# A change to a kernel

A Trainium2 kernel in raw Bass. Each change is traced through the code before it is run; then its result is given, and at the end why.

## The inputs

From the reference program:

~~~python
D_MODEL = 1024
BATCH = 1
SEQ = 256
DEPTH = 2
GRID_W = 64
N_MIXERS = 2
NA_HEADS = 16
NA_HEAD_DIM = D_MODEL // NA_HEADS
NA_KH = 8
NA_KW = 16
DA_HEADS = 8
DA_HEAD_DIM = D_MODEL // (2 * DA_HEADS)
Q_BLOCK = 128
T5_BUCKETS = 32
T5_MAX_DIST = 128
D_FF = 2816
CONV_WIDTH = 3
PLE_DIM = 256
N_NORMS = 5
N_A_LAYERS = (DEPTH + 1) // 2
N_B_LAYERS = DEPTH // 2
EPS = 1e-6
DEPTH_2 = 1
HG_HEADS = 4
HG_KDIM = 128
HG_VDIM = 128
HG_FDIM = HG_HEADS * HG_KDIM
HG_WIDTH = HG_HEADS * HG_VDIM
CHUNK = 64
MLA_HEADS = 4
Q_LORA = 256
KV_LORA = 128
NOPE_DIM = 128
ROPE_DIM = 64
V_DIM = 128
QK_DIM = NOPE_DIM + ROPE_DIM
MLA_WIDTH = MLA_HEADS * V_DIM
QBLOCK = 128
ROPE_THETA = 10000.0
MIX_WIDTH = HG_WIDTH + MLA_WIDTH
IN_SIZES = (HG_FDIM, HG_FDIM, HG_WIDTH, HG_WIDTH, Q_LORA, KV_LORA, ROPE_DIM)
IN_WIDTH = sum(IN_SIZES)
_drawn_inputs = setup_inputs
def setup_inputs(seed=0):
    out = dict(first_inputs(seed))
    for name, value in second_inputs(seed + 1).items():
        if name != "x":
            out[name + "_2"] = value
    return out
def setup_inputs(seed=0):
    import zlib
    import numpy as np
    out = dict(_drawn_inputs(seed))
    spreads = {}
    factors = {'ffn_conv_b': 3.507,
     'ln_ffn1_2': 8.0,
     'ln_mix_2': 6.291,
     'hg_out_norm_2': 26.36,
     'q_a_norm_2': 8.0,
     'kv_a_norm_2': 24.4,
     'ln_ffn2_2': 27.742,
     'ln_ple_2': 64.0,
     'ln_final_2': 8.238,
     'p_2': 3.441,
     'w_ple_gate_2': 5.162,
     'w_ple_proj_2': 3.444}
    for name, (base, spread) in spreads.items():
        noise = np.random.default_rng([zlib.crc32(name.encode()), seed]).standard_normal(out[name].shape)
        drawn = base * np.exp(spread * noise) if base else spread * noise
        out[name] = __import__('jax').numpy.asarray(drawn.astype(out[name].dtype))
    for name, factor in factors.items():
        out[name] = (out[name] * factor).astype(out[name].dtype)
    return out
~~~

## The kernel

This version passes the check below. Parts that the changes do not touch are left out, as marked.

~~~python
from contextlib import ExitStack
import math
import numpy as np
import concourse.bass as bass
from concourse import mybir
ALU = mybir.AluOpType
ACT = mybir.ActivationFunctionType
F32 = mybir.dt.float32
F32R = mybir.dt.float32r
I32 = mybir.dt.int32
AX = mybir.AxisListType
P = 128
S = 256
T = S // P
D = 1024
KT = D // P
BANK = 512
F = 2816
FT = F // P
FB = 256
STEPS = F // FB
EPS = 1e-6
NEG = -1e30
SLAB = 2048
RAW = 3
RING = 5
WORK = 4
NA_HEADS, NA_DIM = 16, 64
NA_ROWS, NA_W, RPB_H, RPB_W = 4, 64, 15, 31
DA_HEADS = 8
LAMBDA_INIT = 0.8 - 0.6 * math.exp(-0.3)
BUCKET_LO = [0, 1, 2, 3, 4, 5, 6, 7, 8, 12, 16, 23, 32, 46, 64, 91, S]
HG_HEADS, HG_DIM = 4, 128
HGW = HG_HEADS * HG_DIM
MLA_HEADS, NOPE, ROPE, VD = 4, 128, 64, 128
QK = NOPE + ROPE
# ... lines 37 to 42 stand in the diff
G_QA, G_SUBLN, N_VEC = 80, 83, 84
N_EARLY = 56
N_CONV = 3 * FT + FT
EARLY_UP = FT - 4
COLUMN_SLABS = {0: [0, 1, 4, 5, 8, 9, 10, 11], 3: [2, 3, 4, 5, 8, 9, 10, 11]}
VALUE_SLABS = {0: [2, 6], 3: [0, 6]}
BANK_ORDER = {0: "c0 c1 c2 c3 taps v0.0 v0.1 T0 c4 V0 T1 c5 V1 c6 c7 v1.0 v1.1 T2 V2 T3 c8 V3 c9 c10 o0 c11 c12 c13"
                 " c14 T4 c15 V4 T5 V5 T6 T7 V6 V7 o1",
              3: "v0.0 n1 v0.1 c0 c1 c2 c3 c4 c5 c6 T0 c7 V0 T1 v1.0 V1 v1.1 T2 V2 T3 c8 V3 c9 c10 o0 c11 c12 c13"
                 " c14 T4 c15 V4 T5 V5 T6 T7 V6 V7 o1"}
def plan(w):
    slabs = []
    G = {}
    H = {}
    B = {}
    count = {"g": 0, "h": 0, "used": 0, "down": 0, "acc": 0, "x": 0}
    evacuations, FREE = [0] * WORK, []
    ev = []
    E = {}
    cols = [0, 0]
    X = {}
    ACC = {}
    def stage(name, groups, steps=()):
        G[name] = count["g"]
        for i in range(groups):
            if i in steps:
                FREE.append(("split", count["h"] + max(n for n, at in enumerate(steps) if at == i) + 1))
            else:
                evacuations[count["g"] % WORK] += 1
                FREE.append(("read", evacuations[count["g"] % WORK]))
            count["g"] += 1
        count["h"] += len(steps)
# ... lines 75 to 108 left out
    for ph, kind in enumerate(PHASES):
# ... lines 110 to 116 left out
        if kind in ("na", "da"):
# ... lines 118 to 137 left out
            for i in range(12):
                if i in COLUMN_SLABS[ph]:
                    n = COLUMN_SLABS[ph].index(i)
# ... lines 141 to 147 left out
        elif kind in ("ffn", "glu"):
# ... lines 149 to 160 left out
            B[f"tiles{ph}"] = (0, FT, 2 * FT, 3 * FT)[(1, 4, 6, 8).index(ph)]
# ... lines 162 to 176 left out
        else:
# ... lines 178 to 184 left out
            norm_stage(ph, 1)
            for t in range(T):
                normalized(f"hg.{t}")
            stage("hf0", 1)
            stage("c1", 1)
            stage("hf1", 1)
            for c0, n, bank in ((4 * HGW, QLORA + KVLORA + ROPE, "c1"), (HGW, HGW, "hf1")):
                for kh in range(2):
                    n_slab(win, kh, c0, n, "used" if kh == 0 else ("bank", G[bank]))
            stage("m", 2, (0, 1) * 3)
            stage("hq0", 1)
            t_slab(win, 0, G["hq0"])
            stage("q", 4)
            add(w["w_q_up_2"][0].rearrange("(k p) n -> p k n", p=P), 2, MLA_HEADS * QK, ("bank", G["q"] + 3))
            stage("kn", 2)
            stage("vm", 2)
            add(w["w_kv_up_2"][0].rearrange("(k p) n -> p k n", p=P), 1, MLA_HEADS * (NOPE + VD),
                ("bank", G["vm"] + 1))
            stage("hq1", 1)
            t_slab(win, 256, G["hq1"])
            stage("qt", 4)
            stage("cum", 2)
            stage("kt", 2)
            stage("hi", 2)
            for kh in range(2):
                n_slab(win, kh, 2 * HGW, HGW, "used" if kh == 0 else ("bank", G["hi"] + 1))
            for kh in range(2):
                n_slab(win, kh, 3 * HGW, HGW, "used" if kh == 0 else ("gate", T))
            for u in range(MLA_HEADS):
                stage(f"T7.{u}", 1)
                if u == MLA_HEADS - 1:
# ... lines 216 to 222 stand in the diff
            stage("om", 2, (0, 1))
            B["wo7"] = len(slabs)
            acc_slabs(w["w_out_2"][0], ph)
        if kind in ("na", "da"):
            order = ("post0", "pre0", "post1", "pre1")
        else:
            order = ("post0", "post1", "pre0", "pre1") if kind == "ffn" else ("pre0", "pre1")
        for name in order:
            n = 3 if kind == "ple" and name == "pre1" else 2
            event(f"{name[:-1]}{ph if name[:4] == 'post' else ph + 1}.{name[-1]}", 1,
                  1.0 / D if kind == "ffn" and name[:4] == "post" else None, n, n)
    return slabs, G, H, B, ev, E, X, ACC, FREE, cols[0]
def two_blocks(nc, w, out):
    slabs, G, H, B, EV, E, X, ACC, FREE, n_cols = plan(w)
    n_slabs = len(slabs)
    ctx = ExitStack()
    with ctx:
        def sb(name, shape, dt=F32):
            return ctx.enter_context(nc.sbuf_tensor(name, shape, dt))
        def sem(name):
            return ctx.enter_context(nc.semaphore(name))
        acc = ctx.enter_context(nc.psum_tensor("acc", [P, 4, BANK], F32))
        work = ctx.enter_context(nc.psum_tensor("work", [P, WORK, BANK], F32))
        raw = sb("raw", [P, RAW, SLAB])
        w_hi = sb("w_hi", [P, RING, SLAB], F32R)
        w_lo = sb("w_lo", [P, RING, SLAB], F32R)
        x = sb("x", [P, T, D])
        xn = sb("xn", [P, T, D])
        pts7 = sb("pts7", [P, 2, BANK])
        hT_both = sb("hT_both", [P, KT, 2, S], F32R)
        hT_hi, hT_lo = hT_both[:, :, 0, :], hT_both[:, :, 1, :]
# ... lines 254 to 269 left out
        rinv = sb("rinv", [P, 4, 4])
        coef = sb("coef", [P, 4, 2])
        grow = sb("grow", [P, 4, T])
        lamc = sb("lamc", [P, 4])
        lame = sb("lame", [P, 2])
        subg = sb("subg", [P, 1])
        trig = sb("trig", [P, 2, T, 32])
        posi = sb("posi", [P, T], I32)
        posf = sb("posf", [P, T])
        Z = sb("Z", [P, 12800])
        def z(a, b, shape=None, parts=P):
            v = Z[0:parts, a:b]
            if shape is None:
                return v
            names = "abcd"[:len(shape)]
            return v.rearrange(f"p ({' '.join(names)}) -> p {' '.join(names)}",
                               **{n: s for n, s in zip(names[1:], shape[1:])})
        qT, kT, vtok = z(0, 2048, (KT, S)), z(2048, 4096, (KT, S)), z(4096, 6144, (T, D))
        bias = z(6144, 9216, (8, 384))
        wmask = z(12504, 12568)
        rpb, sc, pts = z(7680, 9432), z(9432, 11480, (4, BANK)), z(11480, 12504, (2, BANK))
        cbuf, glu, hid32 = z(0, 512, (2, S)), z(512, 1024, (2, S)), z(1024, 1536, (2, S))
        gsum = z(1536, 2048, (2, S))
        pp, prow = z(2048, 4096, (T, D)), z(4096, 4608, (T, 256))
        hq, lg, kin = z(0, 1024, (4, S)), z(1024, 2048, (T, HGW)), z(2048, 3072, (T, HGW))
        hk, bT, hv = z(3072, 4096, (4, S)), z(4096, 5120, (4, S)), z(5120, 6144, (T, HGW))
        lbr, lbt = z(5120, 6144, (2, HGW)), z(4608, 5120)
        qtok = z(3072, 4992, (T, 5 * QK))
        cn, qrt, rt = z(9728, 10496, (T, 384)), z(9728, 10496, (T, 6 * ROPE)), z(10496, 11776, (4, T * 5, 32))
        qn, kn, vm = z(6144, 7168, (4, S)), z(7168, 8192, (4, S)), z(8192, 9216, (T, 512))
        qr, kr = z(9216, 9728, (2, S)), gb[:, HGW:HGW + S]
        sc7 = z(9728, 11776, (4, BANK))
        gate, A = z(6144, 7168, (T, HGW)), z(9728, 11264, (12, P))
        lmask = z(1024, 2048).bitcast(I32).rearrange("p (l t) -> p l t", l=8)
        dec, qk = [z(11776, 12800), z(7168, 8192)], [z(2048, 3072), z(8192, 9216)]
        U = sb("U", [P, P])
        vrow, crow, wrow = z(11480, 11608), z(11608, 11864, (2, P)), z(12248, 12376)
        lamr, lamp = z(11864, 12120, (2, 2, 64)), z(12120, 12248, (2, 64))
        invf, ang, rot, turns = z(4096, 4128), z(4128, 4256, (2, T, 32)), z(4256, 4384), z(4384, 4512)
        ebr = z(9216, 9728, None, 8)
        junk = z(10240, 12288, (4, BANK))
        rb, rb7 = z(12504, 12760), gb[:, HGW + S:HGW + 2 * S]
        tT = sb("tT", [8, 32])
        eb_dram = nc.dram_tensor("eb", (8, 512), F32, kind="Internal").ap()
        landed = [sem(f"landed{i}") for i in range(RAW)]
        hi_done, lo_done = sem("hi_done"), sem("lo_done")
        used, down_done, acc_full = sem("slab_used"), sem("down_done"), sem("acc_full")
        gate_full, gate_read, gate_ready = sem("gate_full"), sem("gate_read"), sem("gate_ready")
        bank_full = [sem(f"bank_full{i}") for i in range(WORK)]
        bank_free = [sem(f"bank_free{i}") for i in range(WORK)]
        x_loaded = [sem(f"x_loaded{i}") for i in range(T)]
        taps_loaded = sem("taps_loaded")
        first_row, rows_loaded, late_rows_loaded, ident_ready, freq_ready = sem("first_row"), sem("rows_loaded"), sem("late_rows_loaded"), sem("ident_ready"), sem("freq_ready")
        lam_loaded, lam_sum, lam_exp = sem("lam_loaded"), sem("lam_sum"), sem("lam_exp")
        pos_loaded, rot_ready, trig_ready = sem("pos_loaded"), sem("rot_ready"), sem("trig_ready")
        t5_loaded, eb_stored = sem("t5_loaded"), sem("eb_stored")
        bias_dma, consts_ready = sem("bias_dma"), sem("consts_ready")
        rpb_loaded, wmask_ready, table_ready = sem("rpb_loaded"), sem("wmask_ready"), sem("table_ready")
        gb_loaded = sem("gb_loaded")
        prow_loaded = sem("prow_loaded")
        sq_done, rstd_done = sem("sq_done"), sem("rstd_done")
        xn_ready, x_ready = sem("xn_ready"), sem("x_ready")
        part_hi, part_ready = sem("part_hi"), sem("part_ready")
        s_full, s_free, max_done = sem("s_full"), sem("s_free"), sem("max_done")
        exp_done, w_ready = sem("exp_done"), sem("w_ready")
        conv_done, act_done = sem("conv_done"), sem("act_done")
        hid_done = sem("hid_done")
        hid_hi_done, hid_ready, sig_done = sem("hid_hi_done"), sem("hid_ready"), sem("sig_done")
        rope_done = sem("rope_done")
# ... lines 339 to 341 left out
        dec_in, dec_done, qk_ready, mask_ready = sem("dec_in"), sem("dec_done"), sem("qk_ready"), sem("mask_ready")
# ... lines 343 to 351 left out
        def evacuated(eng, g):
            kind, n = FREE[g]
            if kind == "split":
                eng.wait_ge(part_ready, n)
            else:
                eng.wait_ge(bank_free[g % WORK], n)
        def open_bank(pe, g):
            if g >= WORK:
                evacuated(pe, g - WORK)
# ... lines 361 to 397 left out
        def split_done(eng, ph, t, k):
            eng.wait_ge(part_ready, H[f"n{ph}.{t}"] - 8 + split_order(ph).index(k) + 1)
# ... lines 400 to 409 left out
        def ple_index(ph):
            return (2, 5, 9).index(ph)
# ... lines 412 to 449 left out
        def _(pool):
# ... lines 451 to 464 left out
            def powers(name):
                while raised[0] <= names.index(name):
# ... lines 467 to 532 left out
            for ph in range(1, 10):
# ... lines 534 to 540 left out
                if ph == 7:
                    powers("ckv1")
                    def fall(i):
                        m = LEVELS[i]
                        bv = bT.rearrange("p a (b r) -> p (a b) r", r=2 * m)
                        dv = dec[i % 2].rearrange("p (b r) -> p b r", r=2 * m)
# ... lines 547 to 549 left out
                        pool.tensor_tensor(dv[:, :, 0:n], bv[:, :, 0:n], over(bv[:, :, m - 1], n), ALU.subtract)\
                            .then_inc(dec_in, 1)
                    for g in range(2):
                        evacuated(pool, G["cum"] + g)
                    fall(0)
                    link(pool.memset(lmask[:, :, :], 1))
                    for i, m in enumerate(LEVELS):
                        done = mask_ready if i == len(LEVELS) - 1 else None
# ... lines 558 to 567 left out
                    evacuated(pool, G["T7.3"])
                    pool.memset(A[:, 0:8, :], 0.0).then_inc(a_cleared, 1)
                    for i in range(2, len(LEVELS) - 1):
                        fall(i)
                    bv = bT.rearrange("p h (c r) -> p h c r", c=4)
                    dv = dec[1].rearrange("p (h c r) -> p h c r", h=4, c=4)
                    last = bv[:, :, :, CHUNK - 1]
                    pool.wait_ge(qk_ready, len(LEVELS) - 2)
                    pool.tensor_tensor(dv[:, :, 0:2, :], bv[:, :, 0:2, :], over(last[:, :, 0:2], CHUNK), ALU.subtract)
                    pool.tensor_copy(dv[:, :, 2, :], bv[:, :, 2, :])
                    link(pool.tensor_tensor(dv[:, :, 3, :], bv[:, :, 3, :], over(last[:, :, 2], CHUNK), ALU.add))
                    pool.tensor_tensor(dv[:, :, 0, :], dv[:, :, 0, :], over(last[:, :, 1], CHUNK), ALU.subtract)\
# ... lines 580 to 582 left out
        def _(act):
            fed = [0]
            def feed(upto):
                while fed[0] < min(upto, n_slabs):
                    n = fed[0]
                    act.wait_ge(landed[n % RAW], 16 * (n // RAW + 1))
                    if n >= RING:
                        released(act, n - RING)
                    size = slabs[n][1] * slabs[n][2]
                    act.activation(w_hi[:, n % RING, 0:size], raw[:, n % RAW, 0:size], ACT.Copy).then_inc(hi_done, 1)
                    fed[0] += 1
# ... lines 594 to 608 left out
            def tile_parts(ph, t, steps=range(8)):
                if ph < 10:
                    for i in steps:
                        if i >= 2:
                            act.wait_ge(part_ready, H[f"n{ph}.{t}"] - 8 + i - 1)
                        elif (ph, t) in ACC_TURN:
                            act.wait_ge(turn_full, 2 * ACC_TURN.index((ph, t)) + i + 1)
# ... lines 616 to 665 left out
            def scales_out(ph):
                act.wait_ge(scales_full, UNSCALED.index(ph) + 1)
# ... lines 668 to 889 left out
            def weights_turned7(u):
                if u >= 2:
                    full(act, G[f"V7.{u - 2}"])
                g = G[f"T7.{u}"]
                evac(g, pts7[:, u % 2, :].rearrange("p (a b) -> p a b", a=4), bank(g, 4))
# ... lines 895 to 951 left out
            def mixer(b):
# ... lines 953 to 973 left out
                def decay(i):
                    m = LEVELS[i]
                    act.wait_ge(dec_in, i + 1)
                    dv = dec[i % 2].rearrange("p (b h r) -> p b h r", h=2, r=m)
                    act.activation(dv[:, :, 0, :], dv[:, :, 0, :], ACT.Exp, scale=-1.0)
                    src = bT.rearrange("p a (b h r) -> p (a b) h r", h=2, r=m)[:, :, 1, :] if m == 64 else dv[:, :, 1, :]
                    act.activation(dv[:, :, 1, :], src, ACT.Exp).then_inc(dec_done, 1)
# ... lines 981 to 994 left out
                        split(aux_hi[:, i, t * P:(t + 1) * P], bank(G["m"] + t)[:, i * P:(i + 1) * P],
                              vecT[:, G_QA + i:G_QA + i + 1])
                scales_out(7)
                feed(b + 8)
                log_forget(0)
                log_forget(1)
                feed(b + 9)
                for t in range(T):
                    evac(G["q"] + 2 * t, qtok[:, t, 0:512], bank(G["q"] + 2 * t))
                    evac(G["q"] + 2 * t + 1, qtok[:, t, 512:768], bank(G["q"] + 2 * t + 1)[:, 0:256])
                for i in range(2):
                    evac(G["kn"] + i, kn[:, 2 * i:2 * i + 2, :], bank(G["kn"] + i, 2))
                for t in range(T):
                    evac(G["vm"] + t, vm[:, t, :], bank(G["vm"] + t))
                feed(b + 11)
                for t in range(T):
                    evac(G["qt"] + t, backwards(qn[:, :, t * P:(t + 1) * P]), bank(G["qt"] + t, 4))
                evac(G["qt"] + 2, backwards(qr.rearrange("p a (t c) -> p (a t) c", t=T)), bank(G["qt"] + 2, 4))
                evac(G["qt"] + 3, kr, bank(G["qt"] + 3)[:, 0:S])
                for i in range(2):
                    evac(G["cum"] + i, bT[:, 2 * i:2 * i + 2, :], bank(G["cum"] + i, 2))
                for i in range(2):
                    evac(G["kt"] + i, hk[:, 2 * i:2 * i + 2, :], bank(G["kt"] + i, 2))
                feed(b + 13)
                decay(0)
                exps7(0)
                exps7(1)
                for t in range(T):
                    full(act, G["hi"] + t)
                    act.activation(hv[:, t, :], bank(G["hi"] + t), ACT.Copy, scale=root(t))\
                        .then_inc(bank_free[(G["hi"] + t) % WORK], 1)
                weights_turned7(0)
# ... lines 1027 to 1034 stand in the diff
                decay(2)
                for t in range(T):
# ... lines 1037 to 1046 stand in the diff
                act.wait_ge(dec_in, len(LEVELS))
                dv = dec[1].rearrange("p (h c r) -> p h c r", h=4, c=4)
                act.activation(dv[:, :, 0:2, :], dv[:, :, 0:2, :], ACT.Exp, scale=-1.0)
                act.activation(dv[:, :, 2:4, :], dv[:, :, 2:4, :], ACT.Exp).then_inc(dec_done, 1)
                feed(b + 17)
                act.wait_ge(gate_read, T)
                for t in range(T):
                    act.activation(gate[:, t, :], gate[:, t, :], ACT.Silu).then_inc(gate_ready, 1)
                evac(G["cross"], A[:, 8:12, :], bank(G["cross"], 4))
                for t in range(T):
                    full(act, G["ho"] + t)
                    for h in range(HG_HEADS):
                        square_sum(xn[:, t, h * P:(h + 1) * P], bank(G["ho"] + t)[:, h * P:(h + 1) * P],
                                   E[f"hg{t}"][1] + h)
                for t in range(T):
                    full(act, G["om"] + t)
                    split(hT_hi[:, 0:4, t * P:(t + 1) * P], bank(G["om"] + t, 4))
            act.dma_start(vrow[0:KT, :], rows[0][0].rearrange("(r p) -> r p", p=P)).then_inc(first_row, 16)
            for t in range(T):
                pre(0, t)
            act.dma_start(z(11864, 12120), bass.AP(w["da_lambda"].tensor, 0, [[0, P], [1, 256]])).then_inc(lam_loaded, 16)
            with nc.allow_non_contiguous_dma(reason="256 positions and 256 table entries, once"):
                act.dma_start(posi[:, :], w["positions_2"][0].rearrange("(t p) -> p t", p=P)).then_inc(pos_loaded, 16)
                act.dma_start(tT[:, :], w["t5_table"].rearrange("b h -> h b")).then_inc(t5_loaded, 16)
            gains(w["norm_g"][0, 1], D)
            evacuated(act, G["vec"])
            tile_parts(0, 0)
            tile_parts(0, 1)
            act.wait_ge(hi_done, 1)
            fed[0] = 1
            feed(3)
            columns_out(0, 0)
# ... lines 1079 to 1108 left out
        def _(dve):
# ... lines 1110 to 1114 left out
            def feed(upto):
                while fed[0] < min(upto, n_slabs):
                    n = fed[0]
                    dve.wait_ge(hi_done, n + 1)
                    size = slabs[n][1] * slabs[n][2]
                    dve.tensor_tensor(w_lo[:, n % RING, 0:size], raw[:, n % RAW, 0:size],
                                      w_hi[:, n % RING, 0:size].bitcast(F32), ALU.subtract).then_inc(lo_done, 1)
                    fed[0] += 1
# ... lines 1123 to 1330 left out
            def scaled_outputs(ph, q):
                i, c = E[f"o{ph}.{q}"]
                dve.wait_ge(rstd_done, i + 3)
                for u in range(4 * q, 4 * q + 4):
                    evacuated(dve, G[f"V{ph}.{u}"])
# ... lines 1336 to 1434 left out
            def output7(u):
                g = G[f"V7.{u}"]
                dve.wait_ge(exp_done, exps_before(7) + 2 * (u + 1))
                link(dve.reciprocal(rinv[:, u % 4, 0:2], rsum[:, u % 4, 0:2]))
                full(dve, g)
                col = u * VD + HGW
                for a in range(2):
                    ins = dve.tensor_scalar(xn[:, 1 - a, col:col + VD], bank(g)[:, a * VD:(a + 1) * VD],
                                            rinv[:, u % 4, a:a + 1], None, ALU.mult)
                ins.then_inc(bank_free[g % WORK], 1)
# ... lines 1445 to 1457 left out
            def ffn(ph, kind):
# ... lines 1459 to 1464 left out
                for c in range(FT):
# ... lines 1466 to 1472 left out
                    evacuated(dve, g)
                    if c == 0:
                        dve.wait_ge(scales_ready, UNSCALED.index(ph) + 1)
# ... lines 1476 to 1497 left out
                    evacuated(dve, g + 1)
# ... lines 1499 to 1542 left out
            def mixer(b):
                def latents(t):
                    i, c = E[f"ckv{t}"]
                    dve.wait_ge(rstd_done, i + 1)
                    g, cq = G[f"c{t}"], E[f"cq{t}"][1]
                    r = E[f"pre7.{t}"][1]
                    dve.tensor_scalar(cn[:, t, 0:QLORA], bank(g)[:, 0:QLORA], rstd[:, cq:cq + 1], rstd[:, r:r + 1],
                                      ALU.mult, ALU.mult)
                    dve.tensor_scalar(cn[:, t, QLORA:384], bank(g)[:, QLORA:384], rstd[:, c:c + 1], rstd[:, r:r + 1],
                                      ALU.mult, ALU.mult)\
                        .then_inc(bank_free[g % WORK], 1)
                def forget(t):
                    dve.wait_ge(f_sig, t + 1)
                    link(dve.tensor_tensor(lg[:, t, :], lg[:, t, :], lbr[:, 1, :], ALU.mult))
                    link(dve.tensor_tensor(lg[:, t, :], lg[:, t, :], lbr[:, 0, :], ALU.add))
                    dve.tensor_scalar(lg[:, t, :], lg[:, t, :], 1e-19, None, ALU.max).then_inc(f_ready, 1)
                    evacuated(dve, G[f"hf{t}"])
                    dve.tensor_tensor(kin[:, t, :], kin[:, t, :], lbr[:, 1, :], ALU.mult).then_inc(kin_ready, 1)
                def rope():
                    for i in range(4):
                        evacuated(dve, G["q"] + i)
                    dve.wait_ge(trig_ready, 1)
                    heads = qtok.rearrange("p t (h c) -> p t h c", h=5)
                    turned_heads = qrt.rearrange("p t (h c) -> p t h c", h=6)
                    x1, x2 = heads[:, :, :, NOPE:NOPE + 32], heads[:, :, :, NOPE + 32:QK]
                    sin, cos = [bass.AP(trig[:, i, :, :].tensor, trig[:, i, :, :].offset,
                                        [trig[:, i, :, :].ap[0], [32, T], [0, 5], [1, 32]]) for i in range(2)]
                    tmp = [rt[:, i, :, :].rearrange("p (t h) c -> p t h c", t=T) for i in range(4)]
                    for i, (u, v) in enumerate(((x1, cos), (x2, sin), (x2, cos), (x1, sin))):
                        ins = dve.tensor_tensor(tmp[i], u, v, ALU.mult)
                    link(ins)
                    dve.tensor_tensor(turned_heads[:, :, 0:5, 0:32], tmp[0], tmp[1], ALU.subtract)
                    link(dve.tensor_tensor(turned_heads[:, :, 0:5, 32:64], tmp[2], tmp[3], ALU.add))
                    dve.tensor_copy(qrt[:, :, 5 * ROPE:6 * ROPE], qrt[:, :, 4 * ROPE:5 * ROPE]).then_inc(rope_done, 1)
                def keyed(i):
                    m = LEVELS[i]
                    halves = dict(h=2, r=m)
                    dv, o = [v.rearrange("p (b h r) -> p b h r", **halves) for v in (dec[i % 2], qk[i % 2])]
                    kv, qv = [v.rearrange("p a (b h r) -> p (a b) h r", **halves) for v in (hk, hq)]
                    dve.wait_ge(dec_done, i + 1)
                    dve.tensor_tensor(o[:, :, 0, :], kv[:, :, 0, :], dv[:, :, 0, :], ALU.mult)
                    dve.tensor_tensor(o[:, :, 1, :], qv[:, :, 1, :], dv[:, :, 1, :], ALU.mult).then_inc(qk_ready, 1)
                def gather(i):
                    for q in range(2):
# ... lines 1587 to 1593 stand in the diff
                def query(i):
                    g = G[f"hq{i}"]
                    full(dve, g)
                    dve.wait_ge(scales_ready, UNSCALED.index(7) + 1)
                    dve.tensor_tensor(hq[:, 2 * i:2 * i + 2, :], bank(g, 2),
                                      bass.AP(rb7.tensor, rb7.offset, [rb7.ap[0], [0, 2], [1, S]]), ALU.mult)\
                        .then_inc(bank_free[g % WORK], 1)
                feed(b + 4)
                tile_parts(7, 1)
                for t in range(T):
                    i, r = E[f"pre7.{t}"]
                    dve.wait_ge(rstd_done, i + 1)
                    dve.tensor_scalar(minus_r[:, t:t + 1], rstd[:, r:r + 1], -1.0, None, ALU.mult).then_inc(minus_ready, 1)
                latents(0)
                feed(b + 5)
                forget(0)
                latents(1)
                feed(b + 7)
                for i in range(3):
                    for t in range(T):
                        tile = slice(t * P, (t + 1) * P)
                        split(aux_lo[:, i, tile], bank(G["m"] + t)[:, i * P:(i + 1) * P], aux_hi[:, i, tile],
                              H["m"] - 5 + 2 * i + t, vecT[:, G_QA + i:G_QA + i + 1])
                forget(1)
                query(0)
                feed(b + 9)
                rope()
                query(1)
                feed(b + 12)
                for i in range(2):
                    evacuated(dve, G["kt"] + i)
                for i in range(2):
                    evacuated(dve, G[f"hq{i}"])
                feed(b + 13)
                scores7(0)
                scores7(1)
                keyed(0)
                feed(b + 14)
                scores7(2)
# ... lines 1633 to 1664 stand in the diff
                def gated(t):
                    i, c = E[f"hg{t}"]
                    dve.wait_ge(rstd_done, i + 1)
                    g, v = G["ho"] + t, xn[:, t, 0:HGW]
                    dve.tensor_tensor(v.rearrange("p (h c) -> p h c", h=4), bank(g, 4),
                                      over(rstd[:, c:c + 4], P), ALU.mult).then_inc(bank_free[g % WORK], 1)
                    evacuated(dve, g)
                    link(dve.tensor_tensor(v, v, gb[:, 0:HGW], ALU.mult))
                    dve.tensor_tensor(v, v, gate[:, t, :], ALU.mult).then_inc(xn_ready, 1)
                gated(0)
                gated(1)
                for t in range(T):
                    tile = slice(t * P, (t + 1) * P)
                    split(hT_lo[:, 0:4, tile], bank(G["om"] + t, 4), hT_hi[:, 0:4, tile], H["om"] - 1 + t)
            g = G["vec"]
            full(dve, g)
            dve.tensor_copy(vecT[:, 0:KT], bank(g)[:, 0:KT]).then_inc(bank_free[g % WORK], 1)
            normed(0, 0)
            evacuated(dve, g)
            def lambdas():
                dve.wait_ge(lam_loaded, 16)
                link(dve.tensor_tensor(lamp, lamr[:, :, 0, :], lamr[:, :, 1, :], ALU.mult))
                dve.tensor_reduce(lamc[:, 0:2], lamp, AX.X, ALU.add).then_inc(lam_sum, 1)
            def rotary():
                dve.wait_ge(pos_loaded, 16)
                dve.wait_ge(freq_ready, 1)
                link(dve.tensor_copy(posf[:, :], posi[:, :]))
                for i in range(2):
                    for t in range(T):
                        ins = dve.tensor_scalar(ang[:, i, t, :], invf, posf[:, t:t + 1], None, ALU.mult)
                link(ins)
                flat = ang.rearrange("p a b c -> p (a b c)")
# ... lines 1697 to 1716 left out
            def taps_out():
# ... lines 1718 to 1726 left out
                evacuated(dve, g)
# ... lines 1728 to 1749 left out
        def _(pe):
# ... lines 1751 to 1912 left out
            def unit_scores(ph, u):
                for i in range(2):
                    evacuated(pe, G[f"c{ph}.{4 * (u // 2) + 2 * i + u % 2}"])
# ... lines 1916 to 1931 left out
            def unit_values(ph, u):
                g = G[f"V{ph}.{u}"]
                b = open_bank(pe, g)
                for j in range(2 if ph == 0 else 1):
                    evacuated(pe, G[f"T{ph}.{u}"] + j)
# ... lines 1937 to 1945 left out
            def output_turn(ph, q):
                if ph == 0:
                    evacuated(pe, G[f"V0.{4 * q + 3}"])
                for t in range(T):
                    if ph == 3:
                        pe.wait_ge(xn_ready, X[f"o3.{q}.{t}"])
# ... lines 1952 to 2172 left out
            def mixer(b):
# ... lines 2174 to 2190 left out
                def gate_piece(t, kh):
                    v = slab(b + 10 + kh)
                    if kh == 0:
                        pe.wait_ge(s_free, units_before[7] + t + 1)
                    for k in range(4):
                        ins = product3(acc[:, t, :], both(hT, every, 4 * kh + k, cols(t)), both(v, every, k, every),
                                       kh == 0 and k == 0, kh == 1 and k == 3)
                    if kh == 1:
                        ins.then_inc(gate_full, 1)
                    elif t == 1:
                        ins.then_inc(used, 1)
                def scores(pair):
                    heads = (2 * pair, 2 * pair + 1)
                    for a in range(2):
                        for u in heads:
                            p = slice(64 * (u % 2), 64 * (u % 2) + 64)
                            pe.matmul(acc[:, u, cols(a, S)], qr[p, pair, cols(1 - a)], kr[p, :], start=True, stop=False)
                        for u in heads:
                            ins = pe.matmul(acc[:, u, cols(a, S)], qn[:, u, cols(1 - a)], kn[:, u, :],
                                            start=False, stop=True)
                            if a == 1:
                                ins.then_inc(s_full, 1)
                def weights(u):
                    pe.wait_ge(exp_done, exps_before(7) + 2 * (u + 1))
                    turn(G[f"T7.{u}"], [sc7[:, u, a * S + k * P:a * S + (k + 1) * P] for k in range(T) for a in range(2)])
                def outputs(u):
                    evacuated(pe, G[f"T7.{u}"])
                    g = G[f"V7.{u}"]
                    d = open_bank(pe, g)
                    for a in range(2):
                        for k in range(T):
                            ins = pe.matmul(d[:, cols(a)], pts7[:, u % 2, cols(2 * k + a)], vm[:, k, cols(u)],
                                            start=k == 0, stop=k == 1)
                    ins.then_inc(bank_full[g % WORK], 1)
                def level(i):
                    q, k = [qk[i % 2].rearrange("p (h t) -> p h t", h=4)] * 2 if LEVELS[i] else (hq, hk)
                    if LEVELS[i]:
                        pe.wait_ge(qk_ready, i + 1)
                    for j in range(2):
                        g = G[f"lev{i}"] + j
                        d = open_bank(pe, g)
                        for h in range(2):
                            for t in range(T):
                                ins = pe.matmul(d[:, cols(2 * h + t)], k[:, 2 * j + h, cols(t)], q[:, 2 * j + h, cols(t)],
                                                start=True, stop=True)
                        ins.then_inc(bank_full[g % WORK], 1)
                n = B["wo7"]
                def late_piece(t, half):
                    if t == 0 and half == 0:
                        pe.wait_ge(part_ready, H["omla"])
                        pe.wait_ge(gate_read, T)
                        pe.wait_ge(s_free, units_before[7] + MLA_HEADS)
                    v = slab(n + half)
                    for k in range(4):
                        ins = product3(acc[:, 2 * t + half, :], both(aux, every, k, cols(t)), both(v, every, k, every),
                                       k == 0, False)
                    if t == 1:
                        ins.then_inc(used, 1)
                latents(0, 0)
                turn_x(7, 1)
                latents(0, 1)
                forget(0, 0)
                forget(0, 1)
                latents(1, 0)
                latents(1, 1)
                forget(1, 0)
                forget(1, 1)
                for t in range(T):
                    evacuated(pe, G[f"c{t}"])
                    turn(G["m"] + t, [cn[:, t, cols(i)] for i in range(3)])
                turn_scales(7)
# ... lines 2262 to 2286 left out
                for i in range(4):
                    evacuated(pe, G["q"] + i)
                for t in range(T):
                    turn(G["qt"] + t, [qtok[:, t, h * QK:h * QK + NOPE] for h in range(MLA_HEADS)])
                pe.wait_ge(rope_done, 1)
                turn(G["qt"] + 2, [qrt[:, t, cols(i)] for i in range(2) for t in range(T)])
                turn(G["qt"] + 3, [qrt[:, t, cols(2)] for t in range(T)])
                pe.wait_ge(lg_ready, T)
                for i in range(2):
                    g = G["cum"] + i
                    d = open_bank(pe, g)
                    for h in range(2):
                        for t in range(T):
                            ins = pe.matmul(d[:, cols(2 * h + t)], lg[:, t, cols(2 * i + h)], U[:, :], start=True, stop=True)
                    ins.then_inc(bank_full[g % WORK], 1)
                pe.wait_ge(kin_ready, T)
                for i in range(2):
                    turn(G["kt"] + i, [kin[:, t, cols(2 * i + h)] for h in range(2) for t in range(T)])
                values(0, 0)
                values(1, 0)
                for i in range(2):
                    evacuated(pe, G["kn"] + i)
                for i in range(4):
                    evacuated(pe, G["qt"] + i)
                scores(0)
                values(0, 1)
                values(1, 1)
                for t in range(T):
                    evacuated(pe, G["vm"] + t)
                weights(0)
                weights(1)
                scores(1)
                outputs(0)
# ... lines 2320 to 2344 stand in the diff
                o3 = qk[1].rearrange("p (h t) -> p h t", h=4)
                for h in range(HG_HEADS):
                    ins = pe.matmul(d[:, cols(h)], o3[:, h, 0:P], o3[:, h, P:S], start=True, stop=True)
# ... lines 2348 to 2354 stand in the diff
                        evacuated(pe, G["cross"])
                    for h in range(HG_HEADS):
                        if t:
                            pe.matmul(d[:, cols(h)], A[:, 8 + h, :], hv[:, 0, cols(h)], start=True, stop=False)
                        ins = pe.matmul(d[:, cols(h)], A[:, 2 * h + t, :], hv[:, t, cols(h)], start=t == 0, stop=True)
                    ins.then_inc(bank_full[(G["ho"] + t) % WORK], 1)
                late_piece(1, 0)
                pe.wait_ge(xn_ready, X["hg.0"])
                turn(G["om"], [xn[:, 0, cols(i)] for i in range(4)])
                late_piece(1, 1)
                pe.wait_ge(xn_ready, X["hg.1"])
                turn(G["om"] + 1, [xn[:, 1, cols(i)] for i in range(4)])
                for t in range(T):
                    pe.wait_ge(part_ready, H["om"] - 1 + t)
                    for half in range(2):
                        acc_piece(n + 2 + half, t, half, 0, False, True).then_inc(acc_full, 1)
                        if t == 1 and half == 0:
                            turn_x(8, 0)
            pe.wait_ge(ident_ready, 1)
            keep_busy(10)
            pe.wait_ge(first_row, 16)
            turn(G["vec"], [vrow[0:KT, :]])
            keep_busy(5)
            turn_x(0, 0)
            keep_busy(8)
            for ph, kind in enumerate(PHASES):
                if kind in ("na", "da"):
                    if ph == 0:
                        turn_x(0, 1)
                        keep_busy(2)
                        attention0()
# ... lines 2386 to 2413 left out
~~~

## The check

Each version is built for the chip and then run in the instruction-level simulator with its race detector on. The run must end, and the outputs must be finite and agree with the reference within bounds. A version can fail by a data race, a semaphore race, a deadlock, NaN or inf, wrong values, a read of memory that it has not written, or a refusal by the build. The simulator fills memory that was never written with NaN and refuses most reads of bytes that still belong to an earlier tile.

## Change 1, to the kernel above

~~~diff
--- before.py
+++ after.py
@@ -37,6 +37,7 @@
 QLORA, KVLORA = 256, 128
 CHUNK = 64
 LEVELS = [64, 32, 16, 8, 4, 2, 1, 0]
+LEVEL_ORDER = [0, 1, 2, 3, 4, 7, 5, 6]
 PHASES = ["na", "ffn", "ple", "da", "ffn", "ple", "glu", "mix", "glu", "ple"]
 UNSCALED = [1, 4, 6, 7, 8]
 GAIN = [0, 8, 16, 24, 32, 40, 48, 56, 64, 72]
@@ -216,7 +217,7 @@
                     stage("lev0", 2)
                 stage(f"V7.{u}", 1)
             stage("omla", 2, (0, 1))
-            for i in range(1, len(LEVELS)):
+            for i in LEVEL_ORDER[1:]:
                 stage(f"lev{i}", 2)
             stage("cross", 1)
             stage("ho", 2)
@@ -1027,8 +1028,8 @@
                 weights_turned7(1)
                 feed(b + 14)
                 exps7(2)
+                weights_turned7(2)
                 exps7(3)
-                weights_turned7(2)
                 weights_turned7(3)
                 decay(1)
                 feed(b + 15)
@@ -1037,10 +1038,10 @@
                     full(act, G["omla"] + t)
                     split(aux_hi[:, :, t * P:(t + 1) * P], backwards(bank(G["omla"] + t, 4)))
                 decay(3)
+                decay(4)
                 act.wait_ge(gate_full, T)
                 for t in range(T):
                     act.activation(gate[:, t, :], acc[:, t, :], ACT.Copy, scale=root(t)).then_inc(gate_read, 1)
-                decay(4)
                 decay(5)
                 decay(6)
                 feed(b + 16)
@@ -1587,7 +1588,7 @@
                         g = G[f"lev{i}"] + q
                         full(dve, g)
                         if i:
-                            evacuated(dve, G[f"lev{i - 1}"] + q)
+                            evacuated(dve, G[f"lev{LEVEL_ORDER[LEVEL_ORDER.index(i) - 1]}"] + q)
                         m = lmask[:, i, :]
                         dve.copy_predicated(A[:, 4 * q:4 * q + 4, :], bass.AP(m.tensor, m.offset, [m.ap[0], [0, 4], [1, P]]),
                                             bank(g, 4)).then_inc(bank_free[g % WORK], 1)
@@ -1633,32 +1634,32 @@
                 scores7(3)
                 output7(0)
                 output7(1)
-                output7(2)
-                output7(3)
-                keyed(1)
                 dve.wait_ge(mask_ready, 1)
                 dve.wait_ge(a_cleared, 1)
                 gather(0)
+                output7(2)
+                keyed(1)
+                output7(3)
                 keyed(2)
                 gather(1)
                 for t in range(T):
                     tile = slice(t * P, (t + 1) * P)
                     split(aux_lo[:, :, tile], backwards(bank(G["omla"] + t, 4)), aux_hi[:, :, tile], H["omla"] - 1 + t)
-                feed(b + 15)
                 keyed(3)
                 gather(2)
                 keyed(4)
+                feed(b + 15)
                 gather(3)
                 keyed(5)
                 gather(4)
+                gather(7)
                 keyed(6)
                 gather(5)
                 dve.wait_ge(dec_done, len(LEVELS))
                 d3, o3 = [v.rearrange("p (h t) -> p h t", h=4) for v in (dec[1], qk[1])]
                 dve.tensor_tensor(o3[:, :, P:S], hq[:, :, P:S], d3[:, :, P:S], ALU.mult)
                 dve.tensor_tensor(o3[:, :, 0:P], hk[:, :, 0:P], d3[:, :, 0:P], ALU.mult).then_inc(qk_ready, 1)
-                gather(len(LEVELS) - 2)
-                gather(len(LEVELS) - 1)
+                gather(6)
                 feed(b + 16)
                 dve.wait_ge(gb_loaded, 16 * 5)
                 dve.wait_ge(gate_ready, T)
@@ -2320,25 +2321,25 @@
                 outputs(1)
                 gate_piece(0, 0)
                 weights(2)
+                level(0)
                 weights(3)
-                level(0)
                 outputs(2)
                 gate_piece(1, 0)
                 outputs(3)
+                level(1)
                 evacuated(pe, G["V7.3"])
                 for t in range(T):
                     turn(G["omla"] + t, [xn[:, t, cols(4 + i)] for i in range(4)])
-                level(1)
                 gate_piece(0, 1)
                 level(2)
                 gate_piece(1, 1)
                 level(3)
                 late_piece(0, 0)
                 level(4)
+                level(7)
                 level(5)
+                level(6)
                 late_piece(0, 1)
-                level(6)
-                level(7)
                 pe.wait_ge(qk_ready, len(LEVELS))
                 g = G["cross"]
                 d = open_bank(pe, g)
@@ -2348,7 +2349,7 @@
                 ins.then_inc(bank_full[g % WORK], 1)
                 for i in range(2):
                     evacuated(pe, G["hi"] + i)
-                    evacuated(pe, G["lev7"] + i)
+                    evacuated(pe, G["lev6"] + i)
                 for t in range(T):
                     d = open_bank(pe, G["ho"] + t)
                     if t:
~~~

### Trace

1. Hunks in order:
   - `LEVEL_ORDER = [0, 1, 2, 3, 4, 7, 5, 6]` is new.
   - `plan` stages lev groups in that order.
   - ACT: `weights_turned7(2)` moves before `exps7(3)`.
   - ACT: `decay(4)` moves before the gate copy.
   - DVE: `gather` waits for the predecessor in `LEVEL_ORDER`.
   - DVE: `gather(0)` and its two waits move ahead of `output7(2)`; `keyed(1)` moves between `output7(2)` and `output7(3)`; `feed(b + 15)` moves after `keyed(4)`; `gather(7)` goes before `keyed(6)`; `gather(6)` is last.
   - PE: `level(0)` goes before `weights(3)`, `level(1)` before the omla turns, `level(7)` before `level(5)`, `level(6)` before `late_piece(0, 1)`.
   - PE: the `ho` wait names lev6.

2. Group numbers, relative to T7.0 = 0: V7.0 = 1, T7.1 = 2, V7.1 = 3, T7.2 = 4, V7.2 = 5, T7.3 = 6, lev0 = 7 and 8, V7.3 = 9, omla = 10 and 11, lev1 = 12 and 13, lev2 = 14 and 15, lev3 = 16 and 17, lev4 = 18 and 19, lev7 = 20 and 21, lev5 = 22 and 23, lev6 = 24 and 25, cross = 26, ho = 27 and 28. `open_bank` waits for g - 4.

3. Does moving `level(0)` ahead of `weights(3)` deadlock? Group 7 needs 3, freed by `output7(1)`; group 8 needs 4, freed by ACT's `weights_turned7(2)`. That call now precedes `exps7(3)` and needs only V7.0 full and T7.2 full. PE's `weights(2)` needs exp_done for unit 2, given by `exps7(2)`. No cycle.

4. Can DVE wait for `a_cleared` before `output7(2)`? Pool waits `evacuated(pool, G["T7.3"])`, then clears A. T7.3 comes from `weights(3)`, which needs `exps7(3)` (fed by `scores7(3)`, earlier on DVE) and group 2 free. ACT's `weights_turned7(3)` needs V7.1 full. None of these needs `output7(2)`, so the wait is met. A overlaps sc7 (9728 on), whose last reader is T7.3, so the clear is ordered too.

5. `level(1)` before omla: group 12 needs 8, freed by `gather(0)`; group 13 needs 9, freed by `output7(3)`; `qk_ready` of 2 comes from `keyed(1)`. DVE runs all three without needing omla. The omla groups 10 and 11 need 6 and 7, both freed. Per-bank order still rises, for example 7, 11, 15.

6. What does the earlier `keyed(1)` write? `dec, qk = [z(11776, 12800), z(7168, 8192)], [z(2048, 3072), z(8192, 9216)]`, so its output is `qk[1]`, columns 8192 to 9216. `vm` is `z(8192, 9216, (T, 512))`: the same bytes. With m = 32 the two products fill both halves of every 64-column block, all 1024 columns.

7. Who still reads vm? PE's `outputs(u)` uses `vm[:, k, cols(u)]`; `outputs(3)` reads 8576 to 8704 and 9088 to 9216. Formerly `output7(3)` preceded `keyed(1)`, and its `full(dve, g)` on V7.3 showed those matmuls complete. Now only `output7(2)` precedes it, waiting on V7.2.

8. Does another wait cover it? `keyed` waits for `dec_done` 2, incremented by `decay(1)`. On ACT that follows `weights_turned7(3)`, which shows T7.3 full and V7.1 full, not V7.3. `decay(1)` also waits for Pool's second `dec_in`. Pool's `fall(1)` lies in the omitted lines, but before the A clear, since the later loop starts at 2. DVE has already passed `a_cleared` before `output7(2)`, while V7.3 (group 9) cannot open until group 5 is freed by `output7(2)`. So `fall(1)` cannot carry evidence of V7.3; a wait on it there would instead hang.

9. The order is therefore bad on every schedule: `output7(2)` releases group 5, which lets PE begin `outputs(3)`, and DVE goes straight on to `keyed(1)` with no wait on those matmuls. VectorE and TensorE run independently unless a semaphore joins them, as the Trainium skill states in its architecture overview. The write to vm and the read for V7.3 are unordered, and head 3 may take keyed products as values.

10. Remaining places: `keyed(3)` follows `gather(1)`, `keyed(4)` follows `gather(2)`, and the cross write follows `gather(5)`, so each qk half has been read. `level(7)` uses hq and hk, which the cross products only read. The lev6 wait names the last gather, after which all of A is written. `decay(4)` waits for Pool's fifth `dec_in`; that wait's Pool side is partly left out, but `gather(2)` and `keyed(3)` need no gate_read. `feed(b + 15)` depends on `decay(4)`, not on `late_piece`. No further fault appears.

11. Ranking: no printed cycle stops the run before `keyed(1)`. The unordered pair on vm is certain, and wrong head-3 values would only be its consequence. The forecast is that the race detector reports the DVE write of `qk[1]` against PE's read of `vm`.

Verdict before the run: it fails with a data race (chance of passing: 4 in 100).

### Result

The version failed with a data race.

~~~text
RaceCondition: Single-core race (core 0)
READ(Z) without proper synchronization with prior op WRITE(Z) which is DVE instruction #1021, but this READ is only synchronized with DVE instructions through #1020.
Prior Instruction I-5122 : DVE TensorTensor wait:S[dec_done]>=2 out=[dt.float32@Z_set+8192:[[12800, 128], [64, 16], [1, 32]]] in=[dt.float32@Z_set+3072:[[12800, 128], [64, 16], [1, 32]], dt.float32@Z_set+7168:[[12800, 128], [64, 16], [1, 32]]] op=AluOpType.mult 
Current Instruction I-11992 :  PE Matmult wait:S[bank_free3]>=63 out=[dt.float32@work_set+1536:[[2048, 128], [1, 128]]] in=[dt.float32@Z_set+8576:[[12800, 128], [1, 128]], dt.float32@pts7_set+512:[[1024, 128], [1, 128]]] start_tensor_calc=True stop_tensor_calc=False tile_size=(128, 128) tile_position=(0, 0) 
~~~

## Trying a fix

Step 9 found this fault. I-5122 is the first product of `keyed(1)`, writing `qk[1]` from column 8192; I-11992 is the first matmul of `outputs(3)`, reading head 3 of `vm` at 8576. `output7(3)`, whose `full` proves those reads finished, must precede `keyed(1)` again.

~~~diff
--- before.py
+++ after.py
@@ -1639,6 +1639,6 @@
                 gather(0)
                 output7(2)
+                output7(3)
                 keyed(1)
-                output7(3)
                 keyed(2)
                 gather(1)
~~~

`full(dve, g)` on V7.3 now stands between PE's last read of `vm` and the write of `qk[1]`. No printed cycle arises: PE issues `outputs(3)` before `level(1)`, so V7.3 needs `output7(2)` but not `keyed(1)`. Lev1 then finds its banks freed by `gather(0)` and `output7(3)`. The early `gather(0)` stays. The risk is a second fault in the new level order or around Pool's left-out lines, which this race may have hidden. Chance of passing: 87 in 100.

The patched version passed the check.

The run confirms that putting `output7(3)` back ahead of `keyed(1)` cures the race; the patched version was not run on a chip. The cause's "must precede `keyed(1)` again" is too strong: `full(dve, G["V7.3"])` directly before `keyed(1)` would supply the same wait. The patch gives up one piece of the change, the place of `keyed(1)` ahead of `output7(3)`; the early `gather(0)` and the new level order stay.

## Why change 1 failed

The rule is from the Trainium skill's architecture overview: engines run in parallel and join only through semaphores, and unsynchronised access to the same memory is a real hazard. Before the change, the `full` inside `output7(3)` joined DVE to PE's last reads of `vm` ahead of the write. Without it, a chip could take keyed products as head 3's values (not run).

The trace in hindsight. The forecast was right. Steps 6 to 9 decided it. One clause of step 10 says too much: the gathers write only `A[:, 0:8, :]`, while `A[:, 8:12, :]` comes from ACT's `evac` of cross, for which PE waits separately. Step 8 placed `fall(1)` in left-out lines by inference, and its argument that a wait there on V7.3 would hang rests on that place before the clear as well as on the printed `a_cleared` wait. In step 10 the Pool side of `decay(4)` rests in part on left-out lines. The patched version keeps the moves questioned in steps 3 and 4 and `level(1)` before the omla turns from step 5, and its run ended, so those doubts about deadlock are settled in the simulator.

To carry over. When a write into an aliased buffer moves ahead of another call on its engine, check whether that call held the only wait proving that the buffer's old readers had finished.
